# A change to a kernel

A Trainium2 kernel in raw Bass. Each change is traced through the code before it is run; then its result is given, and at the end why.

## The inputs

From the reference program:

~~~python
D_MODEL = 1024
BATCH = 1
SEQ = 512
DEPTH = 1
DEC_BATCH = 8
DEC_SEQ = 4
PAST_LEN = 1024
PAGE_SIZE = 128
N_HEADS_A = 8
N_KV_A = 2
HEAD_DIM_A = 64
W_A = N_HEADS_A * HEAD_DIM_A
N_IDX_HEADS = 4
IDX_DIM = 64
TOPK_MAX = 256
Q_BLOCK = 128
ROPE_THETA = 500000.0
ROT_A = HEAD_DIM_A // 4
ROT_IDX = IDX_DIM // 4
N_HEADS_B = 8
HEAD_DIM_B = 64
W_B = N_HEADS_B * HEAD_DIM_B
D_DECAY_LORA = 64
D_AAA_LORA = 64
D_GATE_LORA = 128
RWKV_PROJ = 3 * W_B + D_DECAY_LORA + D_AAA_LORA + D_GATE_LORA
GN_EPS = 64e-5
N_MEM = 256
N_HEADS_C = 4
HEAD_DIM_C = 128
W_C = N_HEADS_C * HEAD_DIM_C
N_BRANCH = 3
D_FF = 4 * D_MODEL
RMS_EPS = 1e-6
IN_SIZES = (W_A, N_KV_A * HEAD_DIM_A, N_KV_A * HEAD_DIM_A, N_IDX_HEADS * IDX_DIM, IDX_DIM,
            N_IDX_HEADS, RWKV_PROJ, W_C, N_BRANCH * D_MODEL)
IN_WIDTH = (W_A + 2 * N_KV_A * HEAD_DIM_A + N_IDX_HEADS * IDX_DIM + IDX_DIM + N_IDX_HEADS
            + RWKV_PROJ + W_C + N_BRANCH * D_MODEL)
~~~

The reference program's inputs, by name, type and shape:

~~~text
x_prompt: float32 [1, 512, 1024]
x_sample: float32 [8, 4, 1024]
mem_prompt: float32 [1, 256, 1024]
cache_k: float32 [80, 128, 2, 64]
cache_v: float32 [80, 128, 2, 64]
cache_idx_k: float32 [80, 128, 64]
cache_mem_k: float32 [8, 256, 4, 128]
cache_mem_v: float32 [8, 256, 4, 128]
state_wkv: float32 [8, 8, 64, 64]
state_shift: float32 [8, 1792]
page_table: int32 [8, 8]
norm_mix_g: float32 [1024]
norm_mem_g: float32 [1024]
norm_mlp_g: float32 [1024]
norm_final_g: float32 [1024]
w_in: float32 [1024, 6468]
b_gate: float32 [3072]
w_mem_kv: float32 [1024, 1024]
rwkv_mu: float32 [1792]
rwkv_w0: float32 [512]
rwkv_w_up: float32 [64, 512]
rwkv_a0: float32 [512]
rwkv_a_up: float32 [64, 512]
rwkv_g_up: float32 [128, 512]
rwkv_k_k: float32 [512]
rwkv_k_a: float32 [512]
rwkv_r_k: float32 [8, 64]
rwkv_ln_g: float32 [512]
rwkv_ln_b: float32 [512]
w_branch_a: float32 [512, 1024]
w_branch_b: float32 [512, 1024]
w_branch_c: float32 [512, 1024]
w_out: float32 [1024, 1024]
w_mlp_up: float32 [1024, 4096]
w_mlp_down: float32 [4096, 1024]
~~~

## The kernel

This version passes the check below. Parts that the changes do not touch are left out, as marked.

~~~python
from contextlib import ExitStack
import numpy as np
import concourse.bass as bass
from concourse import mybir
F32 = mybir.dt.float32
F32R = mybir.dt.float32r
BF16 = mybir.dt.bfloat16
I32 = mybir.dt.int32
U32 = mybir.dt.uint32
ALU = mybir.AluOpType
ACT = mybir.ActivationFunctionType
AX = mybir.AxisListType
P = 128
D = 1024
KT = D // P
SEQ, DB, DS = 512, 8, 4
NS = DB * DS
TOK = SEQ + NS
HALF = TOK // 2
PAST, PAGE, TOPK_P, TOPK_S = 1024, 128, 128, 256
KEYS = PAST + NS
NMEM = 256
PB = 1792
PBT = PB // P
PBW = SEQ + 1 + DB * (DS + 1)
C = 128
NCH = SEQ // C
FF = 4096
NEG, GONE = -1e30, -3e38
EPS, GN_EPS = 1e-6, 64e-5
SLABW = KT * 256
RING = 5
AQ, AK, AV, IQ, IK, PBC = 0, 512, 640, 768, 1024, 1092
CQ = PBC + PB
GATE = CQ + 512
CONSTS = [("ident", 128), ("rot", 128), ("blk", 128), ("ones", 128), ("cos", TOK), ("sin", TOK),
# ... lines 37 to 42 left out
NCONST = _n
def constants():
# ... lines 45 to 53 left out
    pos = np.concatenate([np.arange(SEQ), np.tile(PAST + np.arange(DS), DB)]).astype(np.float32)
# ... lines 55 to 84 left out
VECS = [("norm_mix_g", 8), ("norm_mem_g", 8), ("norm_mlp_g", 8), ("norm_final_g", 8), ("b_gate", 24),
# ... lines 86 to 91 left out
NVEC = _n
MLP_ORDER = [("up", 0), ("up", 1), ("down", 0), ("up", 2), ("down", 1), ("up", 3), ("down", 2), ("down", 3)]
PB_ORDER = [12, 13] + [t for j in range(4) for t in (j, 4 + j, 8 + j)]
def slab_plan():
    def head(base, h):
        return (base + 64 * h, 64)
# ... lines 98 to 131 left out
SLABS = slab_plan()
NSLAB = len(SLABS)
JOBS = job_plan()
NJOB = len(JOBS)
SPLIT0 = next(n for n, j in enumerate(JOBS) if j[0] == "branch")
SPLIT_SLAB = JOBS[SPLIT0][2]
FILL0 = next(n for n, j in enumerate(JOBS) if j[0] == "mk")
LAND = 3
FREED = {}
for _n, _j in enumerate(JOBS):
    FREED[_j[2]] = _n + 1 - (SPLIT0 if _n >= SPLIT0 else 0)
PART = {"source": 0, "merge": 12, "x": KT + 12, "hid": 2 * KT + 12}
def merge_at(m):
    return 2 * (m // 6) + m % 2, m % 6 // 2
def merges(m):
    return sum(m_ % 6 >= 2 for m_ in range(m + 1))
def job_at(kind, i=0):
    return next(n for n, j in enumerate(JOBS) if j[0] == kind and j[1] == i)
def evacuated(n, eng):
    return sum(j[5] == eng for j in JOBS[:n + 1])
def bank_of(n):
    return 2 if FILL0 <= n < SPLIT0 else 2 * (n % 2)
def before_in_bank(n):
    return next((m for m in range(n - 1, -1, -1) if bank_of(m) == bank_of(n)), None)
# ... lines 156 to 194 left out
FILLS, FILLED = fill_plan()
def slabs_before(*parts):
    return 1 + max(JOBS[n][2] for tag in FILLS if any(tag[:len(p)] == p for p in parts) for n, _ in FILLS[tag])
KV_SLAB = slabs_before(("p",), ("need", "cq", 3), ("need", "pb", 13), ("close", "p", 0)) + RING
MKS_SLAB = max(KV_SLAB, slabs_before(("x",)))
MVS_SLAB = max(MKS_SLAB, slabs_before(("c", 0), ("c", 1)))
class Sems(dict):
    def __init__(self, make):
        super().__init__()
        self.make = make
    def __missing__(self, name):
        self[name] = self.make(name)
        return self[name]
class Steps:
    def __init__(self, eng, sem):
        self.eng, self.sem, self.n = eng, sem, 0
    def __call__(self, ins):
        self.n += 1
        ins.then_inc(self.sem, 1)
        self.eng.wait_ge(self.sem, self.n)
def build(nc, i, o):
    with ExitStack() as ctx:
        def sb(name, cols, dt=F32):
            return ctx.enter_context(nc.sbuf_tensor(name, [P, cols], dt))
        s = Sems(lambda name: ctx.enter_context(nc.semaphore(name)))
        cst = sb("cst", NCONST)
        vec = sb("vec", NVEC)
        xT = sb("xT", KT * TOK)
# ... lines 223 to 228 left out
        def over(name, off, cols, dt=F32):
            with ExitStack() as put:
                if off:
                    put.enter_context(nc.sbuf_tensor("under_" + name, [P, off], F32))
                return put.enter_context(nc.sbuf_tensor(name, [P, cols], dt))
        XN, AQO, CQO, RINGO = 0, KT * TOK, 12 * TOK, 16 * TOK
        PBO = RINGO + RING * SLABW
        RO = PBO + -(-PBT * PBW // 8) * 8
        xn, aq, cq = over("xn", XN, KT * TOK), over("aq", AQO, 4 * TOK), over("cq", CQO, 4 * TOK)
        ring, pb, R = over("ring", RINGO, RING * SLABW), over("pb", PBO, PBT * PBW), over("R", RO, 32 * TOK)
        land = over("land", RINGO, LAND * SLABW)
        wh, wl = over("wh", RINGO + 6144, 2048, F32R), over("wl", RINGO + 8192, 2048, F32R)
        FREE = PBO + -(-4 * PBW // 8) * 8
# ... lines 242 to 252 left out
        ps = ctx.enter_context(nc.psum_tensor("ps", [P, 8, 512], F32))
        def cut(t, off, *dims):
            n = int(np.prod(dims))
            a = t[:, off:off + n]
            names = "abc"[:len(dims)]
            if len(dims) == 1:
                return a
            return a.rearrange("p (%s) -> p %s" % (" ".join(names), " ".join(names)), **dict(zip(names, dims)))
        def k_(name):
            off, w = COFF[name]
            return cst[:, off:off + w]
        def v_(name, j=0):
            off, _ = VOFF[name]
            return vec[:, off + j:off + j + 1]
# ... lines 267 to 269 left out
        aq3, cq3 = cut(aq, 0, 4, TOK), cut(cq, 0, 4, TOK)
# ... lines 271 to 280 left out
        B = r0 + 3712 + KEYS // 2
# ... lines 282 to 290 left out
        NB = 28 * TOK
# ... lines 292 to 296 left out
        kvb += [cut(R, B + 5312, 8, 2 * P), cut(R, B + 7360, 8, 2 * P)]
        kvb += [cut(pb, 2048 * n, 8, 2 * P) for n in range(3)]
        za = R[:, B + 2560:B + 3840]
        pr = R[:, B + 4256:B + 5312]
        pt = cut(R, B, 9, P)
        pp, ppt = cut(R, B, 3, 512), cut(R, B + 1536, 2, 4, P)
        zc = R[:, B:B + 32 * 132]
        mks, mvs = cut(xT, 0, 4, 1024), cut(R, B + 4224, 4, 1024)
        cp, cpt = R[:, B + 8320:B + 8320 + NMEM], cut(R, B + 8320 + NMEM, 2, P)
        xp = cut(R, B, 3, 2, NMEM)
        iwc, iws = small[:, 0:20], small[:, 20:21]
        mx, nm, sm, ri = small[:, 24:28], small[:, 28:32], small[:, 32:36], small[:, 36:40]
        epsc, gneps = small[:, 40:41], small[:, 41:42]
        hgate = small[:, 144:168]
        hw0, ha0 = small[:, 44:48], small[:, 48:52]
# ... lines 312 to 314 left out
        r_, k__, v__, lw, L_, a_, kk, kh = slot[:8]
        AR, bt, kt_, tA, tB = cut(R, 8 * TOK, 2, TOK), slot[10], slot[11], slot[12], slot[13]
        y_ = r_
        G = 14 * TOK
# ... lines 319 to 340 left out
        t12, t13 = pb3[:, 12, 0:TOK], pb3[:, 13, 0:TOK]
        def tiles(t, n, pitch=TOK):
            return [t[:, pitch * k:pitch * k + TOK] for k in range(n)]
        X = (tiles(xhi, 8), tiles(xlo, 8))
        AC = tiles(achi, 8)
        HEADS = [(AC[0:4], tiles(alo, 4)), (tiles(bhi, 4), tiles(blo, 4, PBW)), (AC[4:8], tiles(clo, 4))]
        M = (tiles(mhi, 8), tiles(mlo, 8))
        H = [(tiles(hh0, 8), tiles(hl0, 8)), (tiles(hh1, 8), tiles(hl1, 8))]
        SOURCES = []
        for _src, _to in ((aq3, HEADS[0]), (cq3, HEADS[2]), (pb3[:, 0:4, 0:TOK], HEADS[1])):
            SOURCES += [(_src[:, k], _to[0][k], _to[1][k]) for k in range(4)]
        def source_hi(act, n):
            src, hi, _ = SOURCES[n]
            act.activation(hi, src, ACT.Copy).then_inc(s["part_hi"], 1)
        def source_lo(dve, n):
            src, hi, lo = SOURCES[n]
            dve.wait_ge(s["part_hi"], n + 1)
            dve.tensor_tensor(lo, src, hi.bitcast(F32), ALU.subtract).then_inc(s["part_lo"], 1)
        def slab(n):
            w = sum(c for _, c in SLABS[n][3])
            if n >= SPLIT_SLAB:
                return cut(land, (n - SPLIT_SLAB) % LAND * SLABW, SLABS[n][2], w)
            return cut(ring, (n % RING) * SLABW, SLABS[n][2], w)
        def slab_wait(eng, n):
            if n >= SPLIT_SLAB:
                m = n - SPLIT_SLAB
                eng.wait_ge(s[f"land{m % LAND}"], 16 * (m // LAND + 1))
            else:
                eng.wait_ge(s[f"slab{n % RING}"], 16 * (n // RING + 1))
        def split_views(n):
            _, _, sl, c0_, w, _ = JOBS[n]
            kts, q = SLABS[sl][2], n % 2
            return (slab(sl)[:, :, c0_:c0_ + w], cut(wh, 1024 * q, kts, P), cut(wl, 1024 * q, kts, P))
        def weights_hi(act, n):
            if n >= NJOB:
                return
            slab_wait(act, JOBS[n][2])
            act.wait_ge(s["gemm_done"], max(n - 1, SPLIT0))
            src, hi, _ = split_views(n)
            act.activation(hi, src, ACT.Copy).then_inc(s["weights_hi"], 1)
        def weights_lo(dve, n):
            if n >= NJOB:
                return
            dve.wait_ge(s["weights_hi"], n - SPLIT0 + 1)
            src, hi, lo = split_views(n)
            dve.tensor_tensor(lo, src, hi.bitcast(F32), ALU.subtract).then_inc(s["weights_lo"], 1)
        def out_of(n, eng):
            e = JOBS[n][5]
            eng.wait_ge(s["evac_" + e], evacuated(n, e))
        def bank_free(n, eng):
            if before_in_bank(n) is not None:
                out_of(before_in_bank(n), eng)
        def page_dma(eng, dst, pages_of, b, j, sem):
            pg = eng.value_load(pages[0:1, 8 * b + j:8 * b + j + 1], min_val=0, max_val=i["ki"].shape[0] - 1)
            eng.dma_start(dst, pages_of[bass.ds(pg, 1)].rearrange("o p c -> (o p) c")).then_inc(sem, 16)
        def kv_sem(b):
            name, before = (("cache_in0", 0), ("cache_in1", 0), ("cache_in2", 0), ("cache_in3", 0),
                            ("ki_in0", 128 * 4), ("ki_in1", 128 * 4), ("aux_in", 48), ("cache_in0", 128))[b]
            return s[name], before + 128
        def mks_full(b):
            return (256 if b % 4 == 0 else 128) + 16 * (b // 4 + 1)
        def pair(b):
            return ps[:, b:b + 2, 0:HALF]
        def h2(t):
            return t.rearrange("p (h c) -> p h c", h=2)
        ROPE = [("ik", 0, ik), ("iq", 0, iq[:, 0]), ("iq", 1, iq[:, 1])]
        ROPE += [("aq", t, aq3[:, t]) for t in range(4)] + [("ak", 0, ak)]
        NX = 8
        NU = 32
        scale_c = float(np.float32(128.0 ** -0.5))
        block = ctx.enter_context(nc.Block())
        @block.sync
        def _(sp):
            sp.dma_start(xT3, i["xT"]).then_inc(s["inputs_in"], 16)
            sp.dma_start(cst[:, :], i["const"]).then_inc(s["inputs_in"], 16)
            sp.dma_start(vec[:, :], i["vec"]).then_inc(s["inputs_in"], 16)
            def stream(first, last):
                for n in range(first, last):
                    _, _, kts, cols = SLABS[n]
                    w = kts * sum(c for _, c in cols)
                    if n >= RING:
                        sp.wait_ge(s["gemm_done"], FREED[n - RING])
                    off = (n % RING) * SLABW
                    sp.dma_start(ring[:, off:off + w], i["slabs"][n, :, 0:w]).then_inc(s[f"slab{n % RING}"], 16)
# ... lines 425 to 433 left out
            def kv_row(b):
                for j in range(8):
                    page_dma(sp, kvb[b % 7][:, j], i["kv"], b, j, kv_sem(b)[0])
# ... lines 437 to 447 left out
            stream(13, KV_SLAB)
            sp.wait_ge(s["vs_used"], 1)
            kv_row(7)
            def mks_in(b):
                sp.wait_ge(s["mks_used"] if b >= 4 else s["vs_used"], b - 3 if b >= 4 else 8)
                sp.dma_start(mks[:, b % 4], i["mks"][b]).then_inc(s[f"cache_in{b % 4}"], 16)
            def mvs_in(b):
                sp.wait_ge(s["mvs_used"] if b >= 4 else s["vs_used"], b - 3 if b >= 4 else 8)
                sp.dma_start(mvs[:, b % 4], i["mvs"][b]).then_inc(s[f"mvs_in{b % 4}"], 16)
            for b in range(4):
                mks_in(b)
            for b in range(4):
                mvs_in(b)
            stream(KV_SLAB, MKS_SLAB)
            for b in range(4, DB):
                mks_in(b)
            stream(MKS_SLAB, MVS_SLAB)
            for b in range(4, DB):
                mvs_in(b)
            stored_gates = 0
            for n in range(MVS_SLAB, SPLIT_SLAB + RING):
                if n < SPLIT_SLAB:
                    stream(n, n + 1)
                while stored_gates < 24 and JOBS[job_at("gate", stored_gates)][2] <= n - RING:
# ... lines 472 to 475 left out
            def gate_in(m):
                if m >= 3:
                    out_of(job_at("branch", m - 3), sp)
                sp.dma_start(gb[:, m % 3], i["gates"][m]).then_inc(s[f"gate_in{m % 3}"], 16)
            for n in range(SPLIT_SLAB, NSLAB):
# ... lines 481 to 489 left out
                if m == 0:
                    sp.dma_start(xT3, i["xT"]).then_inc(s["inputs_in"], 16)
                if m == 1:
                    sp.wait_ge(s["oB_out"], 4)
# ... lines 494 to 503 left out
        def _(pool):
            step = Steps(pool, s["pool_step"])
# ... lines 506 to 510 left out
            def rope_cos(n):
                kind, idx, raw = ROPE[n]
                out_of(job_at(kind, idx), pool)
                if n == 0:
                    pool.wait_ge(s["inputs_in"], 48)
                if n >= 2:
                    pool.wait_ge(s["rope_out"], n - 1)
                pool.tensor_tensor(rope2[:, n % 2], raw, k_("cos"), ALU.mult).then_inc(s["rope_cos"], 1)
            for n in range(3):
                rope_cos(n)
            pool.wait_ge(s["rope_out"], 1)
            pool.dma_start(o["ikT"], ik[0:64, :]).then_inc(s["stored"], 16)
            for n in range(3, 8):
                rope_cos(n)
            def edges(tiles_):
                pool.memset(pb3[:, tiles_, 0:1], 0.0).then_inc(s["pb_edge"], 1)
                pool.tensor_copy(pb3[:, tiles_, SEQ + 1:PBW:5], cut(sh_in, 0, PBT, DB)[:, tiles_]).then_inc(s["pb_edge"], 1)
# ... lines 528 to 531 left out
            pool.dma_start(lora, i["lora"]).then_inc(s["lora_in"], 16)
            pool.dma_start(o["kT"], ak).then_inc(s["stored"], 16)
            out_of(job_at("av"), pool)
            pool.dma_start(o["vT"], av).then_inc(s["stored"], 16)
            out_of(job_at("mv", 3), pool)
            pool.dma_start(o["mkT"], mkT).then_inc(s["stored"], 16)
            pool.dma_start(o["mv"], mv).then_inc(s["stored"], 16)
            pool.wait_ge(s["vs_used"], 8)
            edges(slice(0, 12))
            pool.wait_ge(s["xav_done"], 8)
            step(pool.memset(zc, 0.0))
            pool.wait_ge(s["oC_out"], 1 + 4)
            pool.wait_ge(s["stored"], 16 * 5)
            so = cut(sh_out, 0, PBT, 9)
            levels = cut(cst, COFF["lev"][0], 4, P)
            def diff(dst, tile):
                cur = pb3[:, tile]
                out_of(job_at("pb", tile), pool)
                pool.tensor_copy(so[:, tile, 0:1], cur[:, SEQ:SEQ + 1])
                pool.tensor_copy(so[:, tile, 1:9], cur[:, SEQ + 5:PBW:5])
                pool.tensor_tensor(dst[:, 0:SEQ], cur[:, 0:SEQ], cur[:, 1:SEQ + 1], ALU.subtract)
                c5 = cur[:, SEQ + 1:PBW].rearrange("p (b c) -> p b c", c=5)
                pool.tensor_tensor(dst[:, SEQ:TOK].rearrange("p (b c) -> p b c", c=4), c5[:, :, 0:4], c5[:, :, 1:5],
                                   ALU.subtract).then_inc(s["diff"], 1)
            pool.wait_ge(s["pb_edge"], 4)
            diff(tA, 12)
            diff(tB, 13)
            diff(k__, 4)
            diff(v__, 8)
            for j in range(4):
                if j:
                    pool.wait_ge(s["oB_out"], j)
                diff(r_, j)
                for hh in range(2):
                    g = 2 * j + hh
                    for c in range(4):
                        pool.wait_ge(s["m4"], 4 * g + c + 1)
                        pool.wait_ge(s["dlow"], 4 * g + c + 1)
                        if g and c == 0:
# ... lines 571 to 592 left out
                pool.dma_start(o["wkvS"][j], t0s).then_inc(s["t0s_out"], 16)
            pool.wait_ge(s["diff"], 14)
            pool.dma_start(o["shT"], sh_out[:, 0:PBT * 9]).then_inc(s["stored"], 16)
            pool.wait_ge(s["stored"], 16 * 6)
            pool.wait_ge(s["T0_out"], 16 * 4)
            pool.wait_ge(s["t0s_out"], 16 * 4)
        @block.tensor
        def _(pe):
            def norm(n, N, src_bank=4):
                hn = N // 2 if N > 512 else N
                for k in range(KT):
                    pe.wait_ge(s["norm_sq"], KT * n + k + 1)
                    for h in range(2 if N > 512 else 1):
                        mm = pe.matmul(ps[:, 4 + h, 0:hn], k_("ones"), nbuf[n][0][:, k % 2, h * hn:(h + 1) * hn],
                                       start=(k == 0), stop=(k == KT - 1))
                    mm.then_inc(s["norm_ss"], 1)
            def job(n, src, only=None):
# ... lines 610 to 613 left out
                W = slab(sl)
# ... lines 615 to 630 left out
            def fill(*tag):
                for n, k in FILLS[tag]:
                    job(n, xn3, only=k)
                    filled[0] = n
            def fill_close(*tag):
                fill("close", *tag)
                out_of(filled[0], pe)
            def rope(n):
                kind, idx, raw = ROPE[n]
                out_of(job_at(kind, idx), pe)
                if n >= 2:
                    pe.wait_ge(s["rope_sin"], n - 1)
                for h in range(2):
                    mm = pe.matmul(ps[:, 4 + 2 * (n % 2) + h, 0:HALF], k_("rot"), raw[:, h * HALF:(h + 1) * HALF],
                                   start=True, stop=True)
                mm.then_inc(s["rope_rot"], 1)
# ... lines 647 to 696 left out
            def unit(u):
                t, h = u // 8, u % 8
                return t, h // 2, slice(64 * (h % 2), 64 * (h % 2) + 64), h % 2
            def turn_bank(u):
                return 1 if u % 2 else 7
            def p_score(u):
                t, ht, hp, half = unit(u)
                if u >= 3:
                    pe.wait_ge(s["p_exp"], u - 2)
                pe.matmul(ps[:, 4 + u % 3, 0:P * (t + 1)], aq3[hp, ht, P * t:P * (t + 1)], ak[hp, 0:P * (t + 1)],
                          start=True, stop=False)
                pe.matmul(ps[:, 4 + u % 3, 0:P * (t + 1)], identb[:, :], biasp[:, t, 0:P * (t + 1)],
                          start=False, stop=True).then_inc(s["p_score"], 1)
            def p_turn(u):
                t, ht, hp, half = unit(u)
                pe.wait_ge(s["p_prob"], u + 1)
                if u >= 2:
                    pe.wait_ge(s["p_pT_out"], u - 1)
                for k in range(t + 1):
                    mm = pe.transpose(ps[:, turn_bank(u), P * k:P * (k + 1)], pp[:, u % 3, P * k:P * (k + 1)], ident)
                mm.then_inc(s["p_pT"], 1)
            def p_out(u):
                t, ht, hp, half = unit(u)
                pe.wait_ge(s["p_pT_out"], u + 1)
                if u % 8 == 0 and t >= 1:
                    pe.wait_ge(s["oA_out"], t)
                for k in range(t + 1):
                    mm = pe.matmul(ps[hp, 0, P * ht:P * (ht + 1)], vt[:, k, hp], ppt[:, u % 2, k],
                                   start=(k == 0), stop=(k == t))
                mm.then_inc(s["pav_done"], 1)
# ... lines 727 to 780 left out
            def x_score(v):
                t, h0 = v // 2, 2 * (v % 2)
                if v >= 3:
                    pe.wait_ge(s["x_exp"], 2 * (v - 2))
                for h in range(2):
                    mm = pe.matmul(ps[:, 4 + v % 3, NMEM * h:NMEM * (h + 1)], cq3[:, h0 + h, P * t:P * (t + 1)],
                                   mkT[:, h0 + h], start=True, stop=True)
                mm.then_inc(s["x_score"], 1)
            def x_turn(v):
                pe.wait_ge(s["x_prob"], v + 1)
                if v >= 2:
                    pe.wait_ge(s["x_pT_out"], v - 1)
                for h in range(2):
                    for m in range(2):
                        mm = pe.transpose(ps[:, turn_bank(v), P * (2 * h + m):P * (2 * h + m + 1)],
                                          xp[:, v % 3, h, P * m:P * (m + 1)], ident)
                mm.then_inc(s["x_pT"], 1)
            def x_out(v):
                t, h0 = v // 2, 2 * (v % 2)
                pe.wait_ge(s["x_pT_out"], v + 1)
                if v % 2 == 0 and t >= 1:
                    pe.wait_ge(s["oC_out"], t)
                for h in range(h0, h0 + 2):
                    for m in range(2):
                        mm = pe.matmul(ps[:, 0, P * h:P * (h + 1)], mv[:, m, P * h:P * (h + 1)],
                                       ppt[:, v % 2, 2 * (h - h0) + m], start=(m == 0), stop=(m == 1))
                mm.then_inc(s["xav_done"], 1)
            for v in range(NX + 3):
                if v < NX:
# ... lines 810 to 814 left out
                fill("x", v)
            pe.wait_ge(s["zc_set"], 1)
            pe.wait_ge(s["x_exp"], 16)
            for b in range(DB):
                pe.wait_ge(s[f"cache_in{b % 4}"], mks_full(b))
                for h in range(4):
                    n = 4 * b + h
                    mm = pe.matmul(ps[:, 4, 0:NMEM], zc[:, P * n:P * (n + 1)], mks[:, b % 4, NMEM * h:NMEM * (h + 1)],
                                   start=(n == 0), stop=(n == 31))
                mm.then_inc(s["mks_used"], 1)
            fill("c", 0)
            pe.wait_ge(s["x_prob"], 9)
            for m in range(2):
                mm = pe.transpose(ps[:, 5, P * m:P * (m + 1)], cp[:, P * m:P * (m + 1)], ident)
            mm.then_inc(s["x_pT"], 1)
            fill("c", 1)
            pe.wait_ge(s["x_pT_out"], 9)
            pe.wait_ge(s["oC_out"], 4)
            for b in range(DB):
                pe.wait_ge(s[f"mvs_in{b % 4}"], 16 * (b // 4 + 1))
                for h in range(4):
                    n = 4 * b + h
                    for m in range(2):
                        mm = pe.matmul(ps[:, 0, 4 * n:4 * n + 4], mvs[:, b % 4, 512 * m + P * h:512 * m + P * (h + 1)],
                                       cpt[:, m, 4 * n:4 * n + 4], start=(m == 0), stop=(m == 1))
                mm.then_inc(s["mvs_used"], 1)
            fill("c", 2)
            def wide(b, w, src):
                for h in range(2):
                    mm = pe.matmul(ps[:, b + h, 0:HALF], w, src[:, h * HALF:(h + 1) * HALF], start=True, stop=True)
                return mm
            def early(j, n):
                cols = slice(P * j, P * (j + 1))
                if n == 0:
                    wide(0, lora[0:64, cols], t12[0:64]).then_inc(s["lora_up"], 1)
                elif n == 1:
                    pe.wait_ge(s["tanhs"], 2 * j + 1)
                    wide(0, lora[64:128, cols], t12[64:128]).then_inc(s["lora_up"], 1)
                else:
                    pe.wait_ge(s["kk_sq"], j + 1)
                    pe.wait_ge(s["tanhs"], 2 * j + 2)
                    wide(0, k_("blk"), tA).then_inc(s["kk_ss"], 1)
            pe.wait_ge(s["oC_out"], 5)
            pe.wait_ge(s["lora_in"], 16)
            for j in range(4):
                if j == 0:
                    fill("need", "pb", 8)
                    pe.wait_ge(s["t12"], 2)
                    for n in range(3):
                        early(0, n)
# ... lines 865 to 1017 left out
            def split_ready(n):
                pe.wait_ge(s["weights_lo"], n - SPLIT0 + 1)
                bank_free(n, pe)
# ... lines 1021 to 1036 left out
            def split_job(n, src):
                split_ready(n)
                split_step(n, src)
            def norm_sum(n, k):
                pe.wait_ge(s["norm_sq"], KT * n + k + 1)
                for h in range(2):
                    mm = pe.matmul(ps[:, 4 + h, 0:HALF], k_("ones"), nbuf[n][0][:, k % 2, h * HALF:(h + 1) * HALF],
                                   start=(k == 0), stop=(k == KT - 1))
                mm.then_inc(s["norm_ss"], 1)
# ... lines 1046 to 1082 left out
        def _(act):
            step = Steps(act, s["act_step"])
            def square(n, src, N, k):
                if KT * n + k >= 2:
                    act.wait_ge(s["norm_ss"], KT * n + k - 1)
                if n >= 2:
                    out_of(job_at("out", k) if n == 2 else job_at("down", 24 + k), act)
                act.activation(nbuf[n][0][:, k % 2, 0:N], src[:, k], ACT.Square).then_inc(s["norm_sq"], 1)
            def norm(n, src, N, first=0):
                for k in range(first, KT):
                    square(n, src, N, k)
                act.wait_ge(s["norm_ss"], KT * (n + 1))
                if n:
                    act.wait_ge(s["norm_rc"], n)
                if N > 512:
                    act.activation(h2(nbuf[n][1][:, 0:N]), pair(4), ACT.Sqrt, bias=epsc, scale=1.0 / D).then_inc(s["norm_rt"], 1)
                else:
                    act.activation(nbuf[n][1][:, 0:N], ps[:, 4, 0:N], ACT.Sqrt, bias=epsc, scale=1.0 / D).then_inc(s["norm_rt"], 1)
# ... lines 1101 to 1132 left out
            def evacs(*tag):
                for n in FILLED[tag]:
                    evac(n)
# ... lines 1136 to 1154 left out
            for u in range(NU + 3):
# ... lines 1156 to 1171 left out
                if u >= 3 and (u - 3) % 8 == 7:
                    t = (u - 3) // 8
                    act.wait_ge(s["pav_done"], u - 2)
                    act.activation(aq3[:, :, P * t:P * (t + 1)], cut(ps[:, 0], 0, 4, P), ACT.Copy).then_inc(s["oA_out"], 1)
                evacs("p", u)
            evacs("need", "cq", 3)
# ... lines 1178 to 1180 left out
            for hb in range(2):
                act.wait_ge(s["s_max"], hb + 1)
                if hb:
                    act.wait_ge(s["s_pT"], hb)
                act.activation(pr, flat, ACT.Exp, bias=nm[:, 0:1], scale=0.125, accum_out=sm[:, 0:1]).then_inc(s["s_exp"], 1)
                act.wait_ge(s["s_pT"], hb + 1)
                if hb:
                    act.wait_ge(s["vs_used"], 4)
                act.activation(pt[:, 0:4], cut(ps[:, 4], 0, 4, P), ACT.Copy).then_inc(s["s_pT_out"], 1)
                act.activation(pt[:, 4:8], cut(ps[:, 5], 0, 4, P), ACT.Copy).then_inc(s["s_pT_out"], 1)
                act.activation(pt[0:NS, 8], ps[0:NS, 6, 0:P], ACT.Copy).then_inc(s["s_pT_out"], 1)
                act.wait_ge(s["vs_used"], 4 * (hb + 1))
                for g in range(2):
                    gp = slice(64 * g, 64 * g + 64)
                    dst = aq3[gp, :, SEQ + 16 * hb:SEQ + 16 * hb + 16].rearrange("p t (b q) -> p b t q", b=4)
                    src = ps[gp, 7, 0:128].rearrange("p (b g t q) -> p b g t q", b=4, g=2, t=4)[:, :, g]
                    act.activation(dst, src, ACT.Copy).then_inc(s["oA_out"], 1)
            for v in range(NX + 3):
                if v < NX:
                    act.wait_ge(s["x_max"], v + 1)
                    if v >= 3:
                        act.wait_ge(s["x_pT"], v - 2)
                    for h in range(2):
                        q = 2 * (v % 2) + h
                        act.activation(xp[:, v % 3, h], ps[:, 4 + v % 3, NMEM * h:NMEM * (h + 1)], ACT.Exp,
                                       bias=nm[:, q:q + 1], scale=scale_c, accum_out=sm[:, q:q + 1]).then_inc(s["x_exp"], 1)
                if 2 <= v < NX + 2:
                    w = v - 2
                    act.wait_ge(s["x_pT"], w + 1)
                    if w >= 2:
                        act.wait_ge(s["xav_done"], w - 1)
                    act.activation(ppt[:, w % 2], cut(ps[:, 1 if w % 2 else 7], 0, 4, P), ACT.Copy).then_inc(s["x_pT_out"], 1)
                if v >= 3 and (v - 3) % 2:
                    t = (v - 3) // 2
                    act.wait_ge(s["xav_done"], v - 2)
                    act.activation(cq3[:, :, P * t:P * (t + 1)], cut(ps[:, 0], 0, 4, P), ACT.Copy).then_inc(s["oC_out"], 1)
                evacs("x", v)
            act.wait_ge(s["x_max"], 9)
            act.activation(cp, ps[:, 4, 0:NMEM], ACT.Exp, bias=nm[:, 0:1], scale=scale_c,
                           accum_out=sm[:, 0:1]).then_inc(s["x_exp"], 1)
            evacs("c", 0)
            act.wait_ge(s["x_pT"], 9)
            act.activation(cpt, cut(ps[:, 5], 0, 2, P), ACT.Copy).then_inc(s["x_pT_out"], 1)
            evacs("c", 1)
            act.wait_ge(s["mvs_used"], 8)
            act.activation(cq3[:, :, SEQ:TOK].rearrange("p h (b q) -> p b h q", b=DB),
                           ps[:, 0, 0:P].rearrange("p (b h q) -> p b h q", b=DB, h=4), ACT.Copy).then_inc(s["oC_out"], 1)
            evacs("c", 2)
            evacs("need", "pb", 8)
            def early(j, n):
                if n == 0:
                    if j:
                        act.wait_ge(s["factors"], j)
                    act.wait_ge(s["lora_up"], 2 * j + 1)
                    act.activation(h2(lw), pair(0), ACT.Tanh, bias=hw0[:, j:j + 1], scale=0.5).then_inc(s["tanhs"], 1)
                elif n == 1:
                    act.wait_ge(s["lora_up"], 2 * j + 2)
                    act.activation(h2(a_), pair(0), ACT.Tanh, bias=ha0[:, j:j + 1], scale=0.5).then_inc(s["tanhs"], 1)
                elif n == 2:
                    act.wait_ge(s["kk"], 2 * j + 1)
                    if j == 0:
                        act.wait_ge(s["t12"], 2)
                    act.activation(tA, kk, ACT.Square).then_inc(s["kk_sq"], 1)
                else:
                    act.wait_ge(s["kk_ss"], j + 1)
                    act.activation(h2(tA), pair(0), ACT.Sqrt).then_inc(s["kk_rt"], 1)
            act.wait_ge(s["mix"], 2)
            act.activation(t12[0:64], tA[0:64], ACT.Tanh)
            act.activation(t12[64:128], tA[64:128], ACT.Copy).then_inc(s["t12"], 1)
            act.activation(t13, tB, ACT.Sigmoid).then_inc(s["t12"], 1)
            for j in range(4):
                if j == 0:
                    act.wait_ge(s["half_bias"], 3)
                    for n in range(4):
                        early(0, n)
                        if n == 0:
# ... lines 1257 to 1259 left out
                act.wait_ge(s["lx"], j + 1)
                act.activation(tA, L_, ACT.Exp).then_inc(s["exps"], 1)
                act.activation(tB, L_, ACT.Exp, scale=-1.0).then_inc(s["exps"], 1)
                act.activation(lw, a_, ACT.Exp).then_inc(s["exps"], 1)
                act.activation(scf, scf, ACT.Exp).then_inc(s["exps"], 1)
# ... lines 1265 to 1270 left out
                for n in range(3):
                    act.activation(tm[:, n], cut(ps[:, n], 0, 4, P), ACT.Copy).then_inc(s["tm_out"], 1)
                act.activation(tms[0:NS], cut(ps[0:NS, 3], 0, 3, P), ACT.Copy).then_inc(s["tm_out"], 1)
                for hh in range(2):
                    g = 2 * j + hh
# ... lines 1276 to 1278 left out
                    for r in range(3):
                        for c in range(4):
                            act.wait_ge(s["round"], 16 * g + 4 * r + c + 1)
                            act.activation(dx[:, c, 0::2], cut(ps[:, 4 + c], 0, 4, P)[:, 0::2], ACT.Copy).then_inc(s["dsq"], 1)
                    for l in range(3):
                        for c in range(4):
                            act.wait_ge(s["mx"], 12 * g + 4 * l + c + 1)
                            act.activation(tt[:, c], ps[:, 4 + c, 0:P], ACT.Copy).then_inc(s["mx_out"], 1)
                    for c in range(4):
                        n = 4 * g + c
                        act.wait_ge(s["z"], n + 1)
                        act.activation(zs, ps[:, 4, 0:64], ACT.Copy).then_inc(s["z_out"], 1)
                        evacs("chunk", n, 0)
                        act.wait_ge(s["u"], n + 1)
                        act.activation(us, ps[:, 5, 0:64], ACT.Copy).then_inc(s["u_out"], 1)
                        evacs("chunk", n, 1)
                        act.wait_ge(s["ychunk"], n + 1)
# ... lines 1296 to 1365 left out
        def _(dve):
# ... lines 1367 to 1382 left out
            def x_rest(k):
                dve.wait_ge(s["part_hi"], PART["x"] + k + 1)
                dve.tensor_tensor(X[1][k], nx[:, k % 2], X[0][k].bitcast(F32), ALU.subtract).then_inc(s["part_lo"], 1)
            def rope(n):
                kind, idx, raw = ROPE[n]
                dve.wait_ge(s["rope_rot"], n + 1)
                if n:
                    dve.wait_ge(s["rope_out"], n)
                dve.tensor_tensor(h2(rope1), pair(4 + 2 * (n % 2)), h2(k_("sin")), ALU.mult).then_inc(s["rope_sin"], 1)
                dve.wait_ge(s["rope_sin"], n + 1)
                dve.wait_ge(s["rope_cos"], n + 1)
                dve.tensor_tensor(raw, rope1, rope2[:, n % 2], ALU.add).then_inc(s["rope_out"], 1)
# ... lines 1395 to 1422 left out
            def take_eight(sc, m8):
                step(dve.max(m8, sc))
                step(dve.match_replace(sc, m8, sc, GONE))
# ... lines 1426 to 1443 left out
            dve.wait_ge(s["ki_used"], 8)
            dve.tensor_scalar(rs, flat, 0.0, iws, ALU.max, ALU.mult).then_inc(s["rs"], 1)
            dve.wait_ge(s["ssum"], 1)
            step(dve.tensor_copy(ss[:, 0:PAST], flat[0:NS, 0:PAST]))
            dve.tensor_tensor(ss[:, PAST:KEYS], flat[0:NS, PAST:KEYS], k_("snew")[0:NS], ALU.add).then_inc(s["ss_out"], 1)
            dve.wait_ge(s["ss_out"], 1)
            for n in range(3, 8):
                rope(n)
            dve.wait_ge(s["pool_step"], 4)
            dve.wait_ge(s["rope_out"], 8)
            for hb in range(2):
# ... lines 1455 to 1460 left out
            for u in range(NU + 1):
                if u < NU:
# ... lines 1463 to 1466 left out
                    step(dve.tensor_reduce(mx[:, q:q + 1], ps[:, 4 + u % 3, 0:P * (t + 1)], AX.X, ALU.max))
                    dve.tensor_scalar(nm[:, q:q + 1], mx[:, q:q + 1], -0.125, None, ALU.mult).then_inc(s["p_max"], 1)
                if u >= 1:
                    w = u - 1
# ... lines 1471 to 1479 left out
            for hb in range(2):
                dve.wait_ge(s["s_score"], hb + 1)
                step(dve.tensor_reduce(mx[:, 0:1], flat, AX.X, ALU.max))
                if hb:
                    dve.wait_ge(s["s_exp"], hb)
                dve.tensor_scalar(nm[:, 0:1], mx[:, 0:1], -0.125, None, ALU.mult).then_inc(s["s_max"], 1)
                dve.wait_ge(s["s_exp"], hb + 1)
                step(dve.reciprocal(ri[:, 0:1], sm[:, 0:1]))
                dve.tensor_scalar(pr, pr, ri[:, 0:1], None, ALU.mult).then_inc(s["s_prob"], 1)
            for v in range(NX + 1):
                if v < NX:
                    q = slice(2 * (v % 2), 2 * (v % 2) + 2)
                    dve.wait_ge(s["x_score"], v + 1)
                    step(dve.tensor_reduce(mx[:, q], cut(ps[:, 4 + v % 3], 0, 2, NMEM), AX.X, ALU.max))
                    if v >= 2:
                        dve.wait_ge(s["x_exp"], 2 * (v - 1))
                    dve.tensor_scalar(nm[:, q], mx[:, q], -scale_c, None, ALU.mult).then_inc(s["x_max"], 1)
                if v >= 1:
                    w = v - 1
                    q = slice(2 * (w % 2), 2 * (w % 2) + 2)
                    dve.wait_ge(s["x_exp"], 2 * (w + 1))
                    step(dve.reciprocal(ri[:, q], sm[:, q]))
                    dve.tensor_tensor(xp[:, w % 3], xp[:, w % 3], ri[:, q].unsqueeze(2).to_broadcast([P, 2, NMEM]),
                                      ALU.mult).then_inc(s["x_prob"], 1)
            dve.wait_ge(s["pool_step"], 5)
            dve.tensor_copy(zc.rearrange("p (b h c) -> p b h c", b=DB, h=4)[:, :, :, 0:4],
                            cq3[:, :, SEQ:TOK].rearrange("p h (b q) -> p b h q", b=DB)).then_inc(s["zc_set"], 1)
            dve.wait_ge(s["mks_used"], 8)
            dve.wait_ge(s["x_prob"], 8)
            step(dve.tensor_reduce(mx[:, 0:1], ps[:, 4, 0:NMEM], AX.X, ALU.max))
            dve.tensor_scalar(nm[:, 0:1], mx[:, 0:1], -scale_c, None, ALU.mult).then_inc(s["x_max"], 1)
            dve.wait_ge(s["x_exp"], 17)
            step(dve.reciprocal(ri[:, 0:1], sm[:, 0:1]))
            dve.tensor_scalar(cp, cp, ri[:, 0:1], None, ALU.mult).then_inc(s["x_prob"], 1)
            def mix(dst, tile, n):
                cur = pb3[:, tile]
                dve.wait_ge(s["diff"], n + 1)
                mu = v_("rwkv_mu", tile)
                dve.scalar_tensor_tensor(dst[:, 0:SEQ], dst[:, 0:SEQ], mu, cur[:, 1:SEQ + 1], ALU.mult, ALU.add)
                d4 = dst[:, SEQ:TOK].rearrange("p (b c) -> p b c", c=4)
                c5 = cur[:, SEQ + 1:PBW].rearrange("p (b c) -> p b c", c=5)
                dve.scalar_tensor_tensor(d4, d4, mu, c5[:, :, 1:5], ALU.mult, ALU.add).then_inc(s["mix"], 1)
            mix(tA, 12, 0)
            mix(tB, 13, 1)
            CL = -0.5 * float(np.exp(-0.5))
            def early(j, n):
                if n == 0:
                    mix(k__, 4 + j, 2 + 3 * j)
                elif n == 1:
                    mix(v__, 8 + j, 3 + 3 * j)
                elif n == 2:
                    dve.wait_ge(s["mix"], 3 + 3 * j)
                    dve.tensor_scalar(kk, k__, v_("rwkv_k_k", j), None, ALU.mult).then_inc(s["kk"], 1)
                elif n == 3:
                    dve.wait_ge(s["tanhs"], 2 * j + 2)
                    step(dve.tensor_scalar(lw, lw, CL, CL, ALU.mult, ALU.add))
                    step(dve.tensor_scalar(a_, a_, 0.5, 0.5, ALU.mult, ALU.add))
                elif n == 4:
                    dve.wait_ge(s["kk_rt"], j + 1)
                    step(dve.tensor_scalar(tA, tA, 1e-12, None, ALU.max))
                    step(dve.reciprocal(tB, tA))
                elif n == 5:
                    dve.tensor_tensor(kk, kk, tB, ALU.mult).then_inc(s["kk"], 1)
                    dve.wait_ge(s["kk"], 2 * j + 2)
                else:
                    step(dve.tensor_scalar(tB, a_, 1.0, v_("rwkv_k_a", j), ALU.subtract, ALU.mult))
                    step(dve.scalar_tensor_tensor(kh, tB, 1.0, k__, ALU.add, ALU.mult))
            for j in range(4):
                if j == 0:
                    for n in range(7):
                        early(0, n)
                else:
                    dve.wait_ge(s["oB_out"], j)
                mix(r_, j, 4 + 3 * j)
                step(dve.tensor_tensor_scan(L_, k_("reset"), lw, 0.0, ALU.mult, ALU.add))
                dve.tensor_tensor(bt, kk, a_, ALU.mult)
                dve.wait_ge(s["mix"], 2 + 3 * (j + 1))
                step(dve.tensor_copy(c0, L_[:, C // 2 - 1:SEQ:C]))
                l3 = L_[:, 0:SEQ].rearrange("p (c t) -> p c t", c=4)
# ... lines 1559 to 1562 left out
                dve.wait_ge(s["exps"], 4 * (j + 1))
                dve.scalar_tensor_tensor(L_, r_, v_("rwkv_r_k", j), kh, ALU.mult, ALU.mult).then_inc(s["rk"], 1)
                dve.tensor_copy(sdec, tA[:, SEQ + 3:TOK:4])
                dve.tensor_tensor(AR[:, 1], r_, tA, ALU.mult)
                dve.scalar_tensor_tensor(AR[:, 0], kk, -1.0, lw, ALU.mult, ALU.mult)
                dve.tensor_tensor(bt, bt, tB, ALU.mult)
                dve.tensor_tensor(kt_, kh, tB, ALU.mult).then_inc(s["factors"], 1)
                dve.wait_ge(s["rk_sum"], j + 1)
                dve.tensor_tensor(h2(L_), pair(6), h2(v__), ALU.mult).then_inc(s["bonus"], 1)
# ... lines 1572 to 1700 left out
_OUTS = {"yT": (P, KT, TOK), "kT": (P, TOK), "vT": (P, TOK), "ikT": (64, TOK), "mkT": (P, 4, NMEM), "mv": (P, 2, 512),
         "wkvP": (4, P, 64), "wkvS": (4, P, DB, 64), "shT": (P, PBT * 9)}
def kernel(**a):
# ... lines 1704 to 1707 left out
    def feat(x):
        return np.ascontiguousarray(x.T.reshape(-1, P, x.shape[0]).transpose(1, 0, 2))
# ... lines 1710 to 1734 left out
    for k, x in ins.items():
        x = np.ascontiguousarray(x)
        arrays["in_" + k] = x
        i[k] = nc.dram_tensor("in_" + k, x.shape, mybir.dt.from_np(x.dtype), kind="ExternalInput").ap()
    for k, shape in _OUTS.items():
        o[k] = nc.dram_tensor("out_" + k, shape, F32, kind="ExternalOutput").ap()
    i["gates"] = nc.dram_tensor("gates", (24, P, TOK), F32, kind="Internal").ap()
# ... lines 1742 to 1756 left out
~~~

## The check

Each version is built for the chip and then run in the instruction-level simulator with its race detector on. The run must end, and the outputs must be finite and agree with the reference within bounds. A version can fail by a data race, a semaphore race, a deadlock, NaN or inf, wrong values, a read of memory that it has not written, or a refusal by the build. The simulator fills memory that was never written with NaN and refuses most reads of bytes that still belong to an earlier tile. The race detector takes semaphore waits and drains, with what follows from them, as order. Queue order serves between TensorE's matmuls and transposes, except in the row-tile case below; on another engine it does not order a compute instruction's write after an earlier compute instruction's read, whatever the distance. It also counts as data races, when nothing orders them, two engines on one PSUM bank and 32-partition quadrant, reads included; two matmuls from different row tiles of one tiling mode into one bank and quadrant; and two Pool instructions in which different Q7 cores both read or both write the same 16 partitions, the cores being counted from each operand's start partition. A wait on an engine's compute instruction covers its earlier compute instructions. Most reads of SBUF or PSUM bytes last written under another tensor's name are refused, padding included.

## Change 1, to the kernel above

~~~diff
--- before.py
+++ after.py
@@ -300,9 +300,10 @@
         pr = R[:, B + 4256:B + 5312]
         pt = cut(R, B, 9, P)
         pp, ppt = cut(R, B, 3, 512), cut(R, B + 1536, 2, 4, P)
-        zc = R[:, B:B + 32 * 132]
-        mks, mvs = cut(xT, 0, 4, 1024), cut(R, B + 4224, 4, 1024)
-        cp, cpt = R[:, B + 8320:B + 8320 + NMEM], cut(R, B + 8320 + NMEM, 2, P)
+        zc = R[:, B + 4224:B + 4224 + 32 * 132]
+        mks = cut(xT, 0, 4, 1024)
+        mvs = [R[:, 3 * TOK:3 * TOK + 1024], R[:, 3 * TOK + 1024:3 * TOK + 2048], R[:, B + 2560:B + 3584]]
+        cp, cpt = R[:, B + 8448:B + 8448 + NMEM], cut(R, B + 8448 + NMEM, 2, P)
         xp = cut(R, B, 3, 2, NMEM)
         iwc, iws = small[:, 0:20], small[:, 20:21]
         mx, nm, sm, ri = small[:, 24:28], small[:, 28:32], small[:, 32:36], small[:, 36:40]
@@ -452,17 +453,19 @@
                 sp.wait_ge(s["mks_used"] if b >= 4 else s["vs_used"], b - 3 if b >= 4 else 8)
                 sp.dma_start(mks[:, b % 4], i["mks"][b]).then_inc(s[f"cache_in{b % 4}"], 16)
             def mvs_in(b):
-                sp.wait_ge(s["mvs_used"] if b >= 4 else s["vs_used"], b - 3 if b >= 4 else 8)
-                sp.dma_start(mvs[:, b % 4], i["mvs"][b]).then_inc(s[f"mvs_in{b % 4}"], 16)
+                if b >= 3:
+                    sp.wait_ge(s["mvs_used"], b - 2)
+                sp.dma_start(mvs[b % 3], i["mvs"][b]).then_inc(s[f"mvs_in{b % 3}"], 16)
             for b in range(4):
                 mks_in(b)
-            for b in range(4):
+            sp.wait_ge(s["stored"], 16 * 5)
+            for b in range(3):
                 mvs_in(b)
             stream(KV_SLAB, MKS_SLAB)
             for b in range(4, DB):
                 mks_in(b)
             stream(MKS_SLAB, MVS_SLAB)
-            for b in range(4, DB):
+            for b in range(3, DB):
                 mvs_in(b)
             stored_gates = 0
             for n in range(MVS_SLAB, SPLIT_SLAB + RING):
@@ -538,9 +541,7 @@
             pool.dma_start(o["mv"], mv).then_inc(s["stored"], 16)
             pool.wait_ge(s["vs_used"], 8)
             edges(slice(0, 12))
-            pool.wait_ge(s["xav_done"], 8)
             step(pool.memset(zc, 0.0))
-            pool.wait_ge(s["oC_out"], 1 + 4)
             pool.wait_ge(s["stored"], 16 * 5)
             so = cut(sh_out, 0, PBT, 9)
             levels = cut(cst, COFF["lev"][0], 4, P)
@@ -555,12 +556,14 @@
                                    ALU.subtract).then_inc(s["diff"], 1)
             pool.wait_ge(s["pb_edge"], 4)
             diff(tA, 12)
-            diff(tB, 13)
+            diff(r_, 13)
             diff(k__, 4)
             diff(v__, 8)
             for j in range(4):
                 if j:
                     pool.wait_ge(s["oB_out"], j)
+                else:
+                    pool.wait_ge(s["t12"], 2)
                 diff(r_, j)
                 for hh in range(2):
                     g = 2 * j + hh
@@ -831,11 +834,11 @@
             pe.wait_ge(s["x_pT_out"], 9)
             pe.wait_ge(s["oC_out"], 4)
             for b in range(DB):
-                pe.wait_ge(s[f"mvs_in{b % 4}"], 16 * (b // 4 + 1))
+                pe.wait_ge(s[f"mvs_in{b % 3}"], 16 * (b // 3 + 1))
                 for h in range(4):
                     n = 4 * b + h
                     for m in range(2):
-                        mm = pe.matmul(ps[:, 0, 4 * n:4 * n + 4], mvs[:, b % 4, 512 * m + P * h:512 * m + P * (h + 1)],
+                        mm = pe.matmul(ps[:, 0, 4 * n:4 * n + 4], mvs[b % 3][:, 512 * m + P * h:512 * m + P * (h + 1)],
                                        cpt[:, m, 4 * n:4 * n + 4], start=(m == 0), stop=(m == 1))
                 mm.then_inc(s["mvs_used"], 1)
             fill("c", 2)
@@ -1215,6 +1218,10 @@
                     act.wait_ge(s["xav_done"], v - 2)
                     act.activation(cq3[:, :, P * t:P * (t + 1)], cut(ps[:, 0], 0, 4, P), ACT.Copy).then_inc(s["oC_out"], 1)
                 evacs("x", v)
+            act.wait_ge(s["mix"], 2)
+            act.activation(t12[0:64], tA[0:64], ACT.Tanh)
+            act.activation(t12[64:128], tA[64:128], ACT.Copy).then_inc(s["t12"], 1)
+            act.activation(t13, r_, ACT.Sigmoid).then_inc(s["t12"], 1)
             act.wait_ge(s["x_max"], 9)
             act.activation(cp, ps[:, 4, 0:NMEM], ACT.Exp, bias=nm[:, 0:1], scale=scale_c,
                            accum_out=sm[:, 0:1]).then_inc(s["x_exp"], 1)
@@ -1244,10 +1251,6 @@
                 else:
                     act.wait_ge(s["kk_ss"], j + 1)
                     act.activation(h2(tA), pair(0), ACT.Sqrt).then_inc(s["kk_rt"], 1)
-            act.wait_ge(s["mix"], 2)
-            act.activation(t12[0:64], tA[0:64], ACT.Tanh)
-            act.activation(t12[64:128], tA[64:128], ACT.Copy).then_inc(s["t12"], 1)
-            act.activation(t13, tB, ACT.Sigmoid).then_inc(s["t12"], 1)
             for j in range(4):
                 if j == 0:
                     act.wait_ge(s["half_bias"], 3)
@@ -1486,31 +1489,6 @@
                 dve.wait_ge(s["s_exp"], hb + 1)
                 step(dve.reciprocal(ri[:, 0:1], sm[:, 0:1]))
                 dve.tensor_scalar(pr, pr, ri[:, 0:1], None, ALU.mult).then_inc(s["s_prob"], 1)
-            for v in range(NX + 1):
-                if v < NX:
-                    q = slice(2 * (v % 2), 2 * (v % 2) + 2)
-                    dve.wait_ge(s["x_score"], v + 1)
-                    step(dve.tensor_reduce(mx[:, q], cut(ps[:, 4 + v % 3], 0, 2, NMEM), AX.X, ALU.max))
-                    if v >= 2:
-                        dve.wait_ge(s["x_exp"], 2 * (v - 1))
-                    dve.tensor_scalar(nm[:, q], mx[:, q], -scale_c, None, ALU.mult).then_inc(s["x_max"], 1)
-                if v >= 1:
-                    w = v - 1
-                    q = slice(2 * (w % 2), 2 * (w % 2) + 2)
-                    dve.wait_ge(s["x_exp"], 2 * (w + 1))
-                    step(dve.reciprocal(ri[:, q], sm[:, q]))
-                    dve.tensor_tensor(xp[:, w % 3], xp[:, w % 3], ri[:, q].unsqueeze(2).to_broadcast([P, 2, NMEM]),
-                                      ALU.mult).then_inc(s["x_prob"], 1)
-            dve.wait_ge(s["pool_step"], 5)
-            dve.tensor_copy(zc.rearrange("p (b h c) -> p b h c", b=DB, h=4)[:, :, :, 0:4],
-                            cq3[:, :, SEQ:TOK].rearrange("p h (b q) -> p b h q", b=DB)).then_inc(s["zc_set"], 1)
-            dve.wait_ge(s["mks_used"], 8)
-            dve.wait_ge(s["x_prob"], 8)
-            step(dve.tensor_reduce(mx[:, 0:1], ps[:, 4, 0:NMEM], AX.X, ALU.max))
-            dve.tensor_scalar(nm[:, 0:1], mx[:, 0:1], -scale_c, None, ALU.mult).then_inc(s["x_max"], 1)
-            dve.wait_ge(s["x_exp"], 17)
-            step(dve.reciprocal(ri[:, 0:1], sm[:, 0:1]))
-            dve.tensor_scalar(cp, cp, ri[:, 0:1], None, ALU.mult).then_inc(s["x_prob"], 1)
             def mix(dst, tile, n):
                 cur = pb3[:, tile]
                 dve.wait_ge(s["diff"], n + 1)
@@ -1519,8 +1497,6 @@
                 d4 = dst[:, SEQ:TOK].rearrange("p (b c) -> p b c", c=4)
                 c5 = cur[:, SEQ + 1:PBW].rearrange("p (b c) -> p b c", c=5)
                 dve.scalar_tensor_tensor(d4, d4, mu, c5[:, :, 1:5], ALU.mult, ALU.add).then_inc(s["mix"], 1)
-            mix(tA, 12, 0)
-            mix(tB, 13, 1)
             CL = -0.5 * float(np.exp(-0.5))
             def early(j, n):
                 if n == 0:
@@ -1544,9 +1520,39 @@
                 else:
                     step(dve.tensor_scalar(tB, a_, 1.0, v_("rwkv_k_a", j), ALU.subtract, ALU.mult))
                     step(dve.scalar_tensor_tensor(kh, tB, 1.0, k__, ALU.add, ALU.mult))
+            for v in range(NX + 1):
+                if v < NX:
+                    q = slice(2 * (v % 2), 2 * (v % 2) + 2)
+                    dve.wait_ge(s["x_score"], v + 1)
+                    step(dve.tensor_reduce(mx[:, q], cut(ps[:, 4 + v % 3], 0, 2, NMEM), AX.X, ALU.max))
+                    if v >= 2:
+                        dve.wait_ge(s["x_exp"], 2 * (v - 1))
+                    dve.tensor_scalar(nm[:, q], mx[:, q], -scale_c, None, ALU.mult).then_inc(s["x_max"], 1)
+                if v >= 1:
+                    w = v - 1
+                    q = slice(2 * (w % 2), 2 * (w % 2) + 2)
+                    dve.wait_ge(s["x_exp"], 2 * (w + 1))
+                    step(dve.reciprocal(ri[:, q], sm[:, q]))
+                    dve.tensor_tensor(xp[:, w % 3], xp[:, w % 3], ri[:, q].unsqueeze(2).to_broadcast([P, 2, NMEM]),
+                                      ALU.mult).then_inc(s["x_prob"], 1)
+            dve.wait_ge(s["pool_step"], 5)
+            dve.tensor_copy(zc.rearrange("p (b h c) -> p b h c", b=DB, h=4)[:, :, :, 0:4],
+                            cq3[:, :, SEQ:TOK].rearrange("p h (b q) -> p b h q", b=DB)).then_inc(s["zc_set"], 1)
+            mix(tA, 12, 0)
+            mix(r_, 13, 1)
+            early(0, 0)
+            dve.wait_ge(s["mks_used"], 8)
+            dve.wait_ge(s["x_prob"], 8)
+            step(dve.tensor_reduce(mx[:, 0:1], ps[:, 4, 0:NMEM], AX.X, ALU.max))
+            dve.tensor_scalar(nm[:, 0:1], mx[:, 0:1], -scale_c, None, ALU.mult).then_inc(s["x_max"], 1)
+            dve.wait_ge(s["x_exp"], 17)
+            step(dve.reciprocal(ri[:, 0:1], sm[:, 0:1]))
+            dve.tensor_scalar(cp, cp, ri[:, 0:1], None, ALU.mult).then_inc(s["x_prob"], 1)
             for j in range(4):
                 if j == 0:
-                    for n in range(7):
+                    for n in range(1, 7):
+                        if n == 2:
+                            dve.wait_ge(s["oC_out"], 5)
                         early(0, n)
                 else:
                     dve.wait_ge(s["oB_out"], j)
~~~

### Trace

1. The hunks in order.
 - Views: `zc` moves from B..B+4224 to B+4224..B+8448. `mvs` becomes three 1024-column views at R 1632..2656, 2656..3680 and B+2560..B+3584. `cp` moves to B+8448..B+8704 and `cpt` to B+8704..B+8960.
 - SP: `mvs_in` uses three slots, a `stored` 80 wait replaces its `vs_used` wait, and `mvs_used` is waited on from b=3.
 - Pool: the waits `xav_done` 8 and `oC_out` 5 go. Tile 13 is differenced into `r_` instead of `tB`, and a `t12` 2 wait precedes `diff(r_, 0)`.
 - PE: `mvs` slot and semaphore go modulo 3.
 - ACT: the t12/t13 block moves from after the `c` phase to just after the x loop, and reads `r_`.
 - DVE: the x loop moves textually below the definitions; `mix(tA)`, `mix(r_, 13, 1)` and `early(0, 0)` run between the `zc` copy and the `mks_used` wait; `early(0, 2)` is preceded by `oC_out` 5.

2. Shapes. `mvs[b % 3]` is [128, 1024], as `mvs[:, b % 4]` was, and the PE slices 512*m + 128*h reach 1024 at most. `zc` has 32*132 = 4224 columns and still splits as 8 x 4 x 132. `cpt` ends at B+8960, while `kvb` already reaches B+9408 in R. All is SBUF fp32 and legal for the same engines as before.

3. The `mvs` ring. SP loads b=0,1,2 freely; b=3 waits `mvs_used` 1 (slot 0 consumed by b=0), b=7 waits 5 (slot 1 consumed by b=4). PE waits 16 at b=0, 32 at b=3 (slot 0), and 48 at b=7 (`mvs_in1`, 7//3 = 2). A second load on one semaphore starts only after PE passed the first wait, so two DMAs never share a count in flight. The DMA page of the Trainium skill says only the full 16 means all data landed; the waits use full multiples.

4. Does SP's `wait_ge(s["stored"], 80)` hang? The five stores are ikT, kT, vT, mkT and mv, all issued by Pool before its `vs_used` wait. The last two need `out_of(job_at("mv", 3))`. Slabs for every `("p",)` fill were streamed ahead of this wait, so the provider does not need SP again. The sixth store, shT, comes after Pool's own wait for 80, so it cannot supply the count. SP has also passed `vs_used` 8 through `mks_in(0)`, so the removed `vs_used` wait of `mvs_in` is still covered.

5. Is `zc`'s new place free when Pool clears it? The printed overlaps are `pr` (B+4256..B+5312) and two `kvb` rows (B+5312..B+9408). Pool waits `vs_used` 8, which PE raises after reading the last rows and after its earlier transposes of `pr`; the ACT and DVE writes of `pr` precede those. The x loop uses `xp` at B..B+1536 and `ppt` at B+1536..B+2560, both below B+4224. That is why `xav_done` 8 was needed before and is not for `zc` now. DVE fills it after `pool_step` 5, PE reads after `zc_set`.

6. `mvs[2]` at B+2560..B+3584 overlaps `za`, the sample-phase buffer, and lies above `ppt`'s end at B+2560. `za`'s uses are in left-out lines; its name and place fit work before `vs_used` 8. `cp` and `cpt` lie above `zc` and in the old last `kvb` row, so ACT's write after `x_max` 9 meets no live reader.

7. `mvs[0]` and `mvs[1]` in 1632..3680. By slot order this is `lw`, `L_`, `a_` and most of `kk` (3264..3808), if `slot` is pitched by TOK as AR at 8*TOK suggests. Could DVE write `kk` while PE still reads `mvs[1]`? `early(0, 2)` is now preceded by `oC_out` 5, which ACT raises after `mvs_used` 8. `lw` and `a_` are first written by ACT's Tanh after `lora_up`, and PE waits `oC_out` 5 before that. `L_` follows on DVE. Closed. Earlier tenants (presumably stored tiles and rope buffers) sit behind `stored` 80 and `vs_used` 8.

8. Pool's early writes: tA at 6528..7072, `r_` 0..544, `k__` 544..1088, `v__` 1088..1632. `oC_out` 5 formerly kept these behind the whole x phase. Could one of them hold `mkT` or `mv`, which x_score and x_out still read? The views are in left-out lines. The printed bounds give B <= 8000 because `kvb` must fit in 17408 columns. `tB` (7072..7616) may reach into `xp` at B, which would explain why tile 13 leaves `tB`. tA lies below tB. No printed line puts `mkT` or `mv` under these slots; this remains a layout risk.

9. tA and `r_` through t12. Pool writes tA (diff 1) and `r_` (diff 2); DVE mixes after each; ACT waits `mix` 2, reads tA and `r_`, and overwrites pb tiles 12 and 13. Pool's reads of those tiles precede `diff`, DVE's precede `mix`. Pool rewrites `r_` only after `t12` 2, which ACT raises with the Sigmoid that reads `r_`. ACT's later Square into tA waits `t12` 2 and `kk` 1. DVE's `mix` numbering remains 12, 13, k, v, r, so `3 + 3 * j` still matches.

10. Cycle through ACT's moved block. ACT stops for `mix` 2 before `x_max` 9. DVE reaches those mixes after the x loop and `zc` copy without needing ACT's later work: `diff` 2 needs `pb_edge` 4 (Pool, after `vs_used` 8) and pb 12 and 13 evacuated. `KV_SLAB` lists `("need", "pb", 13)` beside the p phase, so those jobs belong before the sample phase. No cycle there.

11. Cycle through `early(0, 0)`. DVE waits `diff` 3, so Pool's `out_of(job_at("pb", 4))`. DVE has not yet produced `x_max` 9, and PE needs `x_prob` 9 to go past `fill("c", 0)`. So pb 4 must be filled by the x fills and evacuated by `evacs("x", v)` on ACT, or in some earlier place; if it only fell to `c` or to `fill("need", "pb", 8)`, DVE, Pool, PE and ACT would wait in a ring. PB_ORDER is 12, 13, 0, 4, 8, so pb 4 is second after tile 13, with eleven `fill("x", v)` places available. fill_plan is left out. The split is telling: `early(0, 1)`, which needs pb 8, stays below the cross-attention tail. The assignment cannot be settled from printed lines.

12. Pool's `diff(v__, 8)` comes before its `t12` wait. pb 8 arrives no later than PE's `fill("need", "pb", 8)`, which waits `oC_out` 5, coming from PE, ACT and DVE steps that need only `diff` 3. Pool being parked there blocks nobody before that point. DVE's `oC_out` 5 wait inside the j=0 loop follows its `x_prob` 9, so ACT and PE can supply it.

13. Weighing. Every printed overlap closes. The riskiest new access is the Pool/DVE work in tA, `r_` and `k__` during cross-attention; what printed lines give is the disjoint ranges below B, `vs_used` 8 and `stored` 80. The riskiest wait is `diff` 3 before `x_max` 9, resting on the unseen fill of pb 4. If something fails, it is likely a deadlock or a data race on an unseen tenant. The printed lines forecast a pass.

Verdict before the run: it passes the check (chance of passing: 70 in 100).

### Result

The version passed the check.

## Why change 1 passed

A near version failed with a data race:

~~~text
RaceCondition: Single-core race (core 0)
READ(R) without proper synchronization with prior op WRITE(R) which is DVE instruction #418, but this READ is only synchronized with DVE instructions through #415.
Prior Instruction I-13512 : DVE TensorScalarPtr wait:S[mix]>=3 out=[dt.float32@R_set+3264:[[17408, 128], [1, 544]]] in=[dt.float32@R_set+544:[[17408, 128], [1, 544]], dt.float32@vec_set+78:[[98, 128], [1, 1]]] op0=AluOpType.mult reverse0=False op1=AluOpType.bypass reverse1=False apply_transpose=False is_tensor_scalar_addr=False is_scalar_tensor_tensor=False is_tensor_tensor_scan=False negate_second_output=False  update:S[kk]++1
[cut]
~~~

From that version to this one:

~~~diff
--- before.py
+++ after.py
@@ -1552,4 +1552,6 @@
                 if j == 0:
                     for n in range(1, 7):
+                        if n == 2:
+                            dve.wait_ge(s["oC_out"], 5)
                         early(0, n)
                 else:
~~~

The easiest place to break is `kk`. The message puts the `kk` write of `early(0, 2)` at R 3264..3808, on DVE, waiting only `mix` 3. The change puts `mvs[1]` at `3 * TOK + 1024`, that is 2656..3680, so the two share 3264..3680. PE reads `mvs[1]` for b=1, 4 and 7.

In this version `dve.wait_ge(s["oC_out"], 5)` stands before `early(0, 2)`. ACT raises the fifth `oC_out` after `act.wait_ge(s["mvs_used"], 8)`, and PE raises that eighth count on its last `mvs` matmul. So every `mvs` read is complete before `kk` is written.

The near version differs only by lacking that wait. DVE's `x_prob` 9 wait chain reaches no `mvs` read, so the `kk` write was unordered with them. The message names DVE TensorScalarPtr writing 3264 as the prior operation and a READ of R; the reader is cut off, so PE's `mvs[1]` read is likely, not named.

The deciding rule, from the check, is that only semaphore waits and drains, and what follows from them, order two engines. In the kernel before the change `mvs` lay at B+4224, away from `kk`, and the pre-change order needed no such wait there.

On a chip. No chip run of this version is shown, and a pass in the simulator leaves that open.

The trace in hindsight. Step 7 decided it: it set `kk` at 3264..3808 against `mvs[1]` and closed the overlap with `oC_out` 5. Its slot pitch was a guess; the message confirms 3264 for `kk` and 544 for `k__`.



Steps 6, 8 and 11 rested on left-out lines (`za`, `mkT`, fill_plan). The pass settles that pb 4 is filled in time, so the ring feared in step 11 does not form, and that no tenant races with Pool's early writes in the simulator.

To carry over. When a buffer is moved onto bytes that a later phase writes, find that phase's first writer and check that its waits reach the last read of the moved buffer, on every engine involved.
